# A change to a kernel

A Trainium2 kernel in Tile for eight cores. Each change is traced through the code before it is run; then its result is given, and at the end why.

## The inputs

From the reference program:

~~~python
D_MODEL = 1024
BATCH = 1
SEQ = 512
DEPTH = 1
N_ATTN_HEADS = 8
SUB_HEAD_DIM = 64
V_HEAD_DIM = 2 * SUB_HEAD_DIM
ATTN_WIDTH = N_ATTN_HEADS * V_HEAD_DIM
ROPE_THETA = 10000.0
Q_BLOCK = 128
LAMBDA_BASE = 0.8
LAMBDA_AMP = 0.6
LAMBDA_RATE = 0.3
LRU_WIDTH = 1024
LRU_BLOCKS = 8
LRU_BLOCK_DIM = LRU_WIDTH // LRU_BLOCKS
CONV_WIDTH = 4
CONV_PAD_LEFT = (CONV_WIDTH - 1) // 2
CONV_PAD_RIGHT = CONV_WIDTH - 1 - CONV_PAD_LEFT
LRU_C = 8.0
N_DIRECTIONS = 2
N_GATED_BRANCHES = 2
PROJ_WIDTH = 3 * ATTN_WIDTH + 2 * LRU_WIDTH + N_GATED_BRANCHES * D_MODEL
SPLIT_POINTS = (ATTN_WIDTH, 2 * ATTN_WIDTH, 3 * ATTN_WIDTH,
                3 * ATTN_WIDTH + LRU_WIDTH, 3 * ATTN_WIDTH + 2 * LRU_WIDTH)
N_GROUPS = 4
EXPERTS_PER_GROUP = 4
N_EXPERTS = N_GROUPS * EXPERTS_PER_GROUP
TOP_K_IN_GROUP = 2
EXPERT_HIDDEN = 512
TOKEN_BLOCK = 128
RMS_EPS = 1e-6
kernel_name = "hybrid_diffattn_rglru_hmoe_encoder"
~~~

The reference program's inputs, by name, type and shape, before any split over the cores:

~~~text
x: bfloat16 [1, 512, 1024]
norm1_gain: bfloat16 [1, 1024]
w_in: bfloat16 [1, 1024, 7168]
b_gates: bfloat16 [1, 2048]
q_norm_gain: bfloat16 [1, 64]
k_norm_gain: bfloat16 [1, 64]
lambda_q1: bfloat16 [1, 64]
lambda_k1: bfloat16 [1, 64]
lambda_q2: bfloat16 [1, 64]
lambda_k2: bfloat16 [1, 64]
attn_subln_gain: bfloat16 [1, 128]
w_attn_o: bfloat16 [1, 1024, 1024]
conv_w: bfloat16 [1, 4, 1024]
conv_b: bfloat16 [1, 1024]
lru_wa: bfloat16 [1, 2, 8, 128, 128]
lru_ba: bfloat16 [1, 2, 1024]
lru_wi: bfloat16 [1, 2, 8, 128, 128]
lru_bi: bfloat16 [1, 2, 1024]
lru_lambda: bfloat16 [1, 2, 1024]
w_lru_o: bfloat16 [1, 1024, 1024]
w_out: bfloat16 [1, 1024, 1024]
norm2_gain: bfloat16 [1, 1024]
w_group_router: bfloat16 [1, 1024, 4]
b_group_router: bfloat16 [1, 4]
w_expert_router: bfloat16 [1, 1024, 16]
b_expert_router: bfloat16 [1, 16]
w_expert_gate: bfloat16 [1, 16, 1024, 512]
w_expert_up: bfloat16 [1, 16, 1024, 512]
w_expert_down: bfloat16 [1, 16, 512, 1024]
~~~

## The kernel

This version passes the check below.

~~~python
import math
import numpy as np
import concourse.bass as bass
from concourse import mybir
F32 = mybir.dt.float32
F16 = mybir.dt.float16
BF = mybir.dt.bfloat16
I32 = mybir.dt.int32
ACT = mybir.ActivationFunctionType
ALU = mybir.AluOpType
AX = mybir.AxisListType
CORES = ("core_a", "core_b", "hbm")
GROUPS = [list(range(8))]
EPS = 1e-6
S = 512
C = 192
NS = 4 * C
HS = NS // 2
NT = NS // 128
D = 1024
def input_shard_spec():
    return {
        "lru_wa": (None, None, CORES, None, None),
        "lru_wi": (None, None, CORES, None, None),
        "lru_ba": (None, None, CORES),
        "lru_bi": (None, None, CORES),
        "lru_lambda": (None, None, CORES),
        "conv_w": (None, None, CORES),
        "conv_b": (None, CORES),
        "w_expert_gate": (None, None, None, ("core_b", "hbm")),
        "w_expert_up": (None, None, None, ("core_b", "hbm")),
        "w_expert_down": (None, None, ("core_b", "hbm"), None),
    }
def _tables():
    pos = np.arange(S, dtype=np.float32)
    inv = (10000.0 ** (-np.arange(0, 64, 2, dtype=np.float32) / 64)).astype(np.float32)
    ang = pos[:, None] * inv[None, :]
    cs = np.stack([np.cos(ang), np.sin(ang)]).astype(np.float32)
    return np.ascontiguousarray(cs.reshape(2, 4, 128, 32).transpose(2, 0, 1, 3))
def kernel(tc, ins, outs):
    nc = tc.nc
    V, A, P, T = nc.vector, nc.scalar, nc.gpsimd, nc.tensor
    out = outs[0]
    from contextlib import ExitStack
    with ExitStack() as st:
        sb = st.enter_context(tc.sbuf_pool(name="sb", bufs=1))
        psum = ExitStack()
        pp = psum.enter_context(tc.psum_pool(name="pp", bufs=8))
        front = ExitStack()
        fp = front.enter_context(tc.sbuf_pool(name="fp", bufs=1))
        wk = front.enter_context(tc.sbuf_pool(name="wk", bufs=2))
        def ps(dt=F32):
            return pp.tile([128, 512 if dt == F32 else 1024], dt, tag="ps", name="ps")
        pid = nc.sync.partition_id()
        vr1 = fp.tile([8, 128], BF, name="vr1")
        nc.scalar.dma_start(out=vr1[:], in_=ins["norm1_gain"][0].rearrange("(a b) -> a b", b=128))
        x_sb = fp.tile([128, 4, D], BF, tag="A8", name="x_sb")
        xin = ins["x"][0].rearrange("(t p) d -> p t d", p=128)
        for t in range(4):
            nc.sync.dma_start(out=x_sb[:, t, :], in_=xin[:, t, :])
        w_in = ins["w_in"][0]
        wq = fp.tile([128, 8, 8, 128], BF, tag="W", name="wq")
        def load_w(j):
            nc.sync.dma_start(
                out=wq[:, :, j, :],
                in_=w_in[:, bass.ds(pid * 128 + j * 1024, 128)].rearrange("(k p) n -> p k n", p=128),
            )
        id32 = sb.tile([128, 128], F32, name="id32")
        P.memset(id32[:], 0.0)
        P.affine_select(out=id32[:], in_=id32[:], compare_op=ALU.not_equal, fill=1.0, base=0, pattern=[[-1, 128]], channel_multiplier=1)
        idb = sb.tile([128, 128], BF, name="idb")
        P.memset(idb[:], 0.0)
        P.affine_select(out=idb[:], in_=idb[:], compare_op=ALU.not_equal, fill=1.0, base=0, pattern=[[-1, 128]], channel_multiplier=1)
        vr = fp.tile([16, 128], BF, name="vr")
        V.memset(vr[:], 0.0)
        pidg = nc.gpsimd.partition_id()
        lam_in = fp.tile([128, 6, 64], BF, name="lam_in")
        for i, n in enumerate(("q_norm_gain", "k_norm_gain")):
            nc.gpsimd.dma_start(out=lam_in[:, 4 + i, :], in_=ins[n][0].partition_broadcast(128))
        nc.gpsimd.dma_start(out=vr[0:4, :], in_=ins["conv_w"][0])
        nc.gpsimd.dma_start(out=vr[4:5, :], in_=ins["conv_b"][:, :])
        nc.gpsimd.dma_start(out=vr[5:7, :], in_=ins["lru_ba"][0])
        nc.gpsimd.dma_start(out=vr[7:9, :], in_=ins["lru_bi"][0])
        nc.gpsimd.dma_start(out=vr[9:11, :], in_=ins["lru_lambda"][0])
        bg = ins["b_gates"][0].rearrange("(a c) -> a c", a=2)
        nc.gpsimd.dma_start(out=vr[11:13, :], in_=bg[:, bass.ds(pidg * 128, 128)])
        nc.gpsimd.dma_start(out=vr[13:14, :], in_=ins["attn_subln_gain"][:, :])
        load_w(0)
        load_w(1)
        load_w(2)
        tabs = fp.tile([128, 2, 4, 32], F32, name="tabs")
        nc.sync.dma_start(out=tabs[:], in_=nc.inline_tensor(_tables(), name="ropetab")[:])
        load_w(3)
        lw = fp.tile([128, 2, 2, 128], BF, name="lw")
        nc.sync.dma_start(out=lw[:, 0], in_=ins["lru_wa"][0, :, 0].rearrange("d i o -> i d o"))
        nc.sync.dma_start(out=lw[:, 1], in_=ins["lru_wi"][0, :, 0].rearrange("d i o -> i d o"))
        load_w(4)
        load_w(5)
        load_w(6)
        for i, n in enumerate(("lambda_q1", "lambda_k1", "lambda_q2", "lambda_k2")):
            nc.sync.dma_start(out=lam_in[:, i, :], in_=ins[n][0].partition_broadcast(128))
        br = sb.tile([64, 20], BF, name="br")
        nc.sync.dma_start(out=br[:, 0:4], in_=ins["b_group_router"][0].partition_broadcast(64))
        nc.sync.dma_start(out=br[:, 4:20], in_=ins["b_expert_router"][0].partition_broadcast(64))
        x_own = sb.tile([64, D], BF, name="x_own")
        nc.sync.dma_start(out=x_own[:], in_=ins["x"][0, bass.ds(pid * 64, 64), :])
        n2g = sb.tile([128, 8], BF, name="n2g")
        nc.sync.dma_start(out=n2g[:], in_=ins["norm2_gain"][0].rearrange("(p k) -> p k", k=8))
        wr = sb.tile([128, 8, 20], BF, name="wr")
        nc.sync.dma_start(out=wr[:, :, 0:4], in_=ins["w_group_router"][0].rearrange("(p k) n -> p k n", k=8))
        nc.sync.dma_start(out=wr[:, :, 4:20], in_=ins["w_expert_router"][0].rearrange("(p k) n -> p k n", k=8))
        w_ao = sb.tile([128, 8, D], BF, name="w_ao")
        w_lo = sb.tile([128, 8, D], BF, name="w_lo")
        w_ou = sb.tile([128, 8, 8, 128], BF, name="w_ou")
        for w_sb, n in ((w_lo, "w_lru_o"), (w_ao, "w_attn_o")):
            src = ins[n][0].rearrange("(k p) n -> p k n", p=128)
            for h in range(2):
                nc.sync.dma_start(out=w_sb[:, 4 * h : 4 * h + 4], in_=src[:, 4 * h : 4 * h + 4])
        wg = sb.tile([128, 8, 8, 128], BF, name="wg")
        wu = sb.tile([128, 8, 8, 128], BF, name="wu")
        half = pid // 4
        def load_e(w_sb, n, h):
            src = ins[n][0].rearrange("(i a) (p k) n -> a p i k n", a=2, k=8)
            nc.sync.dma_start(out=w_sb[:, 2 * h : 2 * h + 2], in_=src[bass.ds(half, 1), :, 2 * h : 2 * h + 2].squeeze(0))
        for h in range(4):
            load_e(wg, "w_expert_gate", h)
        nc.scalar.preload_act_table_set("natural_log_exp_and_others")
        id16 = sb.tile([128, 128], F16, name="id16")
        V.tensor_copy(id16[:], id32[:])
        ones = sb.tile([128, 128], F32, name="ones")
        V.memset(ones[:], 1.0)
        eps_t = sb.tile([128, 1], F32, name="eps_t")
        V.memset(eps_t[:], EPS)
        tiny = sb.tile([128, 1], F32, name="tiny")
        V.memset(tiny[:], 1e-36)
        def rsqrt(dst, a, scale):
            pr = a.shape[0]
            A.activation(dst, a, ACT.Ln, bias=eps_t[:pr], scale=scale)
            return A.activation(dst, dst, ACT.Exp, scale=-0.5)
        def newton(y, a, scale):
            pr, n = a.shape
            g = wk.tile([128, 4], F32, tag="nwg", name="nwg")[:pr, :n]
            t = wk.tile([128, 4], F32, tag="nwt", name="nwt")[:pr, :n]
            V.tensor_scalar(g, a, -0.5 * scale, -0.5 * EPS, ALU.mult, ALU.add)
            V.tensor_tensor(t, y, y, ALU.mult)
            V.tensor_tensor(t, t, g, ALU.mult)
            V.scalar_tensor_tensor(y, t, 1.5, y, ALU.add, ALU.mult)
        ss = fp.tile([128, 4], F32, name="ss")
        xh = fp.tile([128, 8, S], F16, name="xh")
        xl = fp.tile([128, 8, S], F16, tag="B8", name="xl")
        def sumsq(t):
            junk = wk.tile([128, D], BF, tag="f", bufs=4, name="junk")
            A.activation(junk[:], x_sb[:, t, :], ACT.Square, accum_out=ss[:, t : t + 1])
        with tc.manual_schedule(engines={mybir.EngineType.Activation, mybir.EngineType.DVE, mybir.EngineType.PE}):
            pv = ps(BF)
            T.transpose(pv[:, 0:8], vr1[:], idb[0:8, 0:8])
            vg = fp.tile([128, 8], F32, name="vg")
            A.copy(vg[:], pv[:, 0:8])
            sumsq(0)
            sumsq(1)
            for k in range(8):
                p = ps(BF)
                for t in range(4):
                    T.transpose(p[:, t * 128 : t * 128 + 128], x_sb[:, t, k * 128 : k * 128 + 128], idb[:])
                A.activation(xh[:, k, :], p[:, 0:512], ACT.Copy, scale=vg[:, k : k + 1])
                V.scalar_tensor_tensor(xl[:, k, :], p[:, 0:512], vg[:, k : k + 1], xh[:, k, :], ALU.mult, ALU.subtract)
            sumsq(2)
            sumsq(3)
            rx = fp.tile([128, 4], F32, name="rx")
            rsqrt(rx[:], ss[:], 1.0 / D)
            newton(rx[:], ss[:], 1.0 / D)
        def proj_qk(t):
            p = ps()
            for k in range(8):
                for h, src in enumerate((xh, xl)):
                    T.matmul(p[:, 0:256], lhsT=src[:, k, t * 128 : t * 128 + 128], rhs=wq[:, k, 0:2, :].rearrange("p a b -> p (a b)"), start=(k == 0 and h == 0), stop=(k == 7 and h == 1))
            return p
        def proj_T(j):
            p = ps()
            for k in range(8):
                T.matmul(p[:], lhsT=wq[:, k, j, :], rhs=xh[:, k, :], start=(k == 0), stop=(k == 7))
            return p
        dg = fp.tile([128, 4, 128], F32, tag="dg", name="dg")
        for t in range(4):
            V.tensor_scalar(dg[:, t, :], id32[:], rx[:, t : t + 1], None, ALU.mult)
        ta = fp.tile([128, 4, 2, 2, 32], F32, name="ta")
        tb = fp.tile([128, 4, 2, 2, 32], F32, name="tb")
        gq = fp.tile([128, 2, 2, 32], F32, name="gq")
        P.tensor_scalar(gq[:, 0], lam_in[:, 4, :].rearrange("p (a b) -> p a b", a=2), 0.125, None, ALU.mult)
        P.tensor_copy(gq[:, 1], lam_in[:, 5, :].rearrange("p (a b) -> p a b", a=2))
        gqn = fp.tile([128, 2, 32], F32, name="gqn")
        P.tensor_scalar(gqn[:], gq[:, :, 1, :], -1.0, None, ALU.mult)
        for i in range(2):
            for h in range(2):
                P.tensor_tensor(ta[:, :, i, h, :], tabs[:, 0], gq[:, i, h, :].unsqueeze(1).to_broadcast([128, 4, 32]), ALU.mult)
                g = gq[:, i, 0, :] if h else gqn[:, i, :]
                P.tensor_tensor(tb[:, :, i, h, :], tabs[:, 1], g.unsqueeze(1).to_broadcast([128, 4, 32]), ALU.mult)
        vh = fp.tile([128, 4, 128], F16, name="vh")
        vl = fp.tile([128, 4, 128], F16, name="vl")
        ms = fp.tile([128, 4, 4], F32, name="ms")
        q0 = fp.tile([128, 4, 4, 64], F32, name="q0")
        QS = fp.tile([128, 4, 6, 128], F16, name="QS")
        fr = fp.tile([128, 4, 4], F32, name="fr")
        def norm(t, p):
            A.activation(q0[:, t].rearrange("p a b -> p (a b)"), p[:, 0:256], ACT.Copy, scale=rx[:, t : t + 1])
            sq = wk.tile([128, 4, 64], F32, name="sq")
            A.activation(sq[:].rearrange("p a b -> p (a b)"), p[:, 0:256], ACT.Square, scale=rx[:, t : t + 1])
            V.tensor_reduce(ms[:, t, :], sq[:], AX.X, ALU.add)
            return rsqrt(fr[:, t], ms[:, t, :], 1.0 / 64)
        def rope(t):
            newton(fr[:, t], ms[:, t, :], 1.0 / 64)
            qt = q0[:, t]
            V.tensor_tensor(qt, qt, fr[:, t].unsqueeze(2).to_broadcast([128, 4, 64]), ALU.mult)
            qv = qt.rearrange("p (i c) d -> p i c d", i=2)
            m1 = wk.tile([128, 2, 2, 64], F32, name="m1")
            m2 = wk.tile([128, 2, 2, 64], F32, name="m2")
            for h in range(2):
                for i in range(2):
                    P.tensor_tensor(m2[:, i, :, 32 * h : 32 * h + 32], qv[:, i, :, 32 - 32 * h : 64 - 32 * h], tb[:, t, i, h, :].unsqueeze(1).to_broadcast([128, 2, 32]), ALU.mult)
            V.tensor_tensor(m1[:], qv, ta[:, t].rearrange("p i a b -> p i (a b)").unsqueeze(2).to_broadcast([128, 2, 2, 64]), ALU.mult)
            V.tensor_tensor(m1[:], m1[:], m2[:], ALU.add)
            A.copy(QS[:, t, 0:2, 0:64], m1[:, 0])
            for c in range(2):
                P.tensor_copy(QS[:, t, 2 + c, :].rearrange("p (a b) -> p a b", a=2), m1[:, 1, c, :].unsqueeze(1).to_broadcast([128, 2, 64]))
            V.tensor_tensor(QS[:, t, 0:2, 64:128], m1[:, 0], QS[:, t, 0:2, 0:64], ALU.subtract)
            V.tensor_tensor(QS[:, t, 4:6, 0:64], m1[:, 1], QS[:, t, 2:4, 0:64], ALU.subtract)
            P.tensor_copy(QS[:, t, 4:6, 64:128], QS[:, t, 4:6, 0:64])
        logs = [norm(t, proj_qk(t)) for t in range(4)]
        pv2 = ps(BF)
        T.transpose(pv2[:, 0:16], vr[:], idb[0:16, 0:16])
        vc = fp.tile([128, 16], F32, name="vc")
        V.tensor_copy(vc[:], pv2[:, 0:16])
        cd = fp.tile([128, 4, 128], BF, name="cd")
        for j in range(4):
            P.tensor_scalar(cd[:, j, :], idb[:], vc[:, j : j + 1], None, ALU.mult)
        sp = fp.tile([128, 2], F32, name="sp")
        nl = fp.tile([128, 2], F32, name="nl")
        V.tensor_scalar(nl[:], vc[:, 9:11], -1.0, None, ALU.mult)
        al = fp.tile([128, 2], F32, name="al")
        V.tensor_tensor(al[:], nl[:], vc[:, 9:11], ALU.min)
        A.activation(sp[:], al[:], ACT.Exp)
        logs.append(A.activation(sp[:], sp[:], ACT.Ln, bias=1.0))
        pR = ps()
        T.matmul(pR[:], lhsT=ones[:], rhs=dg[:].rearrange("p a b -> p (a b)"), start=True, stop=True)
        with ExitStack() as after:
            for i in logs:
                after.enter_context(tc.issue_after(i.ins))
            pret = tc.keep_in_program_order(A.preload_act_table(ACT.Tanh))
        early = ExitStack()
        early.enter_context(tc.issue_after(pret.ins))
        R = fp.tile([128, S], F32, name="R")
        A.copy(R[:], pR[:])
        rope(0)
        lx = fp.tile([128, S + 3], F16, name="lx")
        V.memset(lx[:, 0:1], 0.0)
        V.memset(lx[:, S + 1 : S + 3], 0.0)
        pl = proj_T(3)
        V.tensor_tensor(lx[:, 1 : S + 1], pl[:], R[:], ALU.mult)
        V.scalar_tensor_tensor(sp[:], nl[:], 0.0, sp[:], ALU.max, ALU.add)
        sp4 = fp.tile([128, 2], F32, name="sp4")
        V.tensor_scalar(sp4[:], sp[:], 4.0, None, ALU.mult)
        sp4n = fp.tile([128, 2], F32, name="sp4n")
        V.tensor_scalar(sp4n[:], sp[:], -4.0, None, ALU.mult)
        hb = fp.tile([128, 8], F32, name="hb")
        V.tensor_scalar(hb[:, 0:8], vc[:, 5:13], 0.5, None, ALU.mult)
        pgate = [proj_T(5)]
        pvv = ps()
        def project_v(t):
            for k in range(8):
                for h, src in enumerate((xh, xl)):
                    T.matmul(pvv[:, t * 128 : t * 128 + 128], lhsT=src[:, k, t * 128 : t * 128 + 128], rhs=wq[:, k, 2, :], start=(k == 0 and h == 0), stop=(k == 7 and h == 1))
        project_v(0)
        project_v(1)
        pc = ps()
        for j in range(4):
            T.matmul(pc[:], lhsT=cd[:, j, :], rhs=lx[:, j : j + S], start=(j == 0), stop=(j == 3))
        xr = fp.tile([128, S], F16, name="xr")
        A.activation(xr[:], pc[:], ACT.Identity, bias=vc[:, 4:5])
        project_v(2)
        rope(1)
        rope(2)
        rope(3)
        lp = fp.tile([128, 2, 64], F32, name="lp")
        lamp = lam_in[:, 0:4, :].rearrange("p (a b) d -> p a b d", b=2)
        V.tensor_tensor(lp[:], lamp[:, :, 0, :], lamp[:, :, 1, :], ALU.mult)
        ls = fp.tile([128, 2], F32, name="ls")
        V.tensor_reduce(ls[:], lp[:], AX.X, ALU.add)
        le = fp.tile([128, 2], F32, name="le")
        A.activation(le[:], ls[:], ACT.Exp)
        lam_init = 0.8 - 0.6 * math.exp(-0.3 * 0)
        nlam = fp.tile([128, 1], F32, name="nlam")
        V.scalar_tensor_tensor(nlam[:], le[:, 1:2], -lam_init, le[:, 0:1], ALU.add, ALU.subtract)
        sg = fp.tile([128, 1], F32, name="sg")
        V.tensor_scalar(sg[:], vc[:, 13:14], 1.0 - lam_init, None, ALU.mult)
        LA = fp.tile([128, 4, S], F32, tag="A8", name="LA")
        LZ = fp.tile([128, 2, S], F32, name="LZ")
        ga = fp.tile([128, 8, 2, 64], F32, name="ga")
        def gate(i):
            gt = wk.tile([128, S], F32, tag="f", bufs=4, name="gt")
            V.tensor_tensor(gt[:], pgate[i][:], R[:], ALU.mult)
            ins_ = A.activation(gt[:], gt[:], ACT.Tanh, bias=hb[:, 6 + i : 7 + i], scale=0.5)
            P.tensor_scalar(ga[:, :, i, :], gt[:].rearrange("p (s f) -> p s f", s=8), 0.5, 0.5, ALU.mult, ALU.add)
            return ins_
        def recur(d):
            pa = ps()
            T.matmul(pa[:], lhsT=lw[:, 0, d, :], rhs=xr[:], start=True, stop=True)
            pi = ps()
            T.matmul(pi[:], lhsT=lw[:, 1, d, :], rhs=xr[:], start=True, stop=True)
            tha = wk.tile([128, S], F32, tag="f", bufs=4, name="tha")
            A.activation(tha[:], pa[:], ACT.Tanh, bias=hb[:, d : d + 1], scale=0.5)
            thi = wk.tile([128, S], F32, tag="f", bufs=4, name="thi")
            A.activation(thi[:], pi[:], ACT.Tanh, bias=hb[:, 2 + d : 3 + d], scale=0.5)
            A.activation(LA[:, d], tha[:], ACT.Exp, bias=sp4n[:, d : d + 1], scale=sp4n[:, d : d + 1])
            A.activation(LZ[:, d], tha[:], ACT.Tanh, bias=sp4[:, d : d + 1], scale=sp4[:, d : d + 1])
            a2 = wk.tile([128, S], F32, tag="f", bufs=4, name="a2")
            P.tensor_tensor(a2[:], LA[:, d], LA[:, d], ALU.mult)
            V.scalar_tensor_tensor(LA[:, 2 + d], thi[:], 1.0, xr[:], ALU.add, ALU.mult)
            V.scalar_tensor_tensor(LZ[:, d], a2[:], 1.0, LZ[:, d], ALU.add, ALU.mult)
        recur(0)
        gate(0)
        pg = proj_T(4)
        gg = fp.tile([128, S], F32, tag="dg", name="gg")
        V.tensor_tensor(gg[:], pg[:], R[:], ALU.mult)
        g2 = wk.tile([128, S], F32, tag="f", bufs=4, name="g2")
        P.tensor_tensor(g2[:], gg[:], gg[:], ALU.mult)
        recur(1)
        V.scalar_tensor_tensor(g2[:], g2[:], 1.0 / 0.044715, gg[:], ALU.add, ALU.mult)
        tg = A.activation(g2[:], g2[:], ACT.Tanh, scale=0.044715 * math.sqrt(2.0 / math.pi))
        pgate.append(proj_T(6))
        tgate = gate(1)
        QT = fp.tile([128, 6, S], F16, name="QT")
        for i in range(6):
            p = ps(F16)
            for t in range(4):
                T.transpose(p[:, t * 128 : t * 128 + 128], QS[:, t, i, :], id16[:])
            (A.copy if i % 2 else V.tensor_copy)(QT[:, i, :], p[:, 0:512])
        project_v(3)
        of = fp.tile([128, 4, 128], F32, name="of")
        V.tensor_tensor(of[:], pvv[:].rearrange("p (t d) -> p t d", t=4), rx[:].unsqueeze(2).to_broadcast([128, 4, 128]), ALU.mult)
        A.copy(vh[:].rearrange("p a b -> p (a b)"), of[:].rearrange("p a b -> p (a b)"))
        P.tensor_tensor(vl[:], of[:], vh[:], ALU.subtract)
        V.scalar_tensor_tensor(gg[:], g2[:], 1.0, gg[:], ALU.add, ALU.mult)
        early.close()
        with tc.issue_after(tg.ins), tc.issue_after(tgate.ins):
            pre = tc.keep_in_program_order(nc.scalar.preload_act_table_set("natural_log_exp_and_others"))
        def scores(qt):
            es = []
            sm = wk.tile([128, 2], F32, tag="sm", bufs=3, name="sm")
            for c in range(2):
                p = ps()
                for h in range(2):
                    T.matmul(p[:], lhsT=QT[:, c, qt * 128 : qt * 128 + 128], rhs=QT[:, 2 + 2 * h + c, :], start=(h == 0), stop=(h == 1))
                nm = wk.tile([128, 1], F32, tag="nm", bufs=4, name="nm")
                V.tensor_reduce(nm[:], p[:], AX.X, ALU.max, negate=True)
                e = wk.tile([128, S], F16, tag="e", bufs=6, name="e")
                A.activation(e[:], p[:], ACT.Exp, bias=nm[:], accum_out=sm[:, c : c + 1])
                es.append(e)
            return es, sm
        sy = fp.tile([128, 8, 2, 64], F16, name="sy")
        yy = fp.tile([128, S], F16, name="yy")
        mso = fp.tile([128, 4], F32, name="mso")
        ro = fp.tile([128, 4], F32, name="ro")
        poT = None
        PTs, rss = {}, {}
        def flip_e(qt):
            es, sm = st_[qt]
            p = ps(F16)
            for c in range(2):
                for kb in range(4):
                    T.transpose(p[:, c * 512 + kb * 128 : c * 512 + kb * 128 + 128], es[c][:, kb * 128 : kb * 128 + 128], id16[:])
            PT = wk.tile([128, 8, 128], F16, tag="PT", bufs=2, name="PT")
            V.tensor_copy(PT[:, 0:4].rearrange("p a b -> p (a b)"), p[:, 0:512])
            A.copy(PT[:, 4:8].rearrange("p a b -> p (a b)"), p[:, 512:1024])
            rs = wk.tile([128, 2], F32, tag="rs", bufs=4, name="rs")
            V.reciprocal(rs[:], sm[:])
            V.tensor_tensor(rs[:, 1:2], rs[:, 1:2], nlam[:], ALU.mult)
            PTs[qt], rss[qt] = PT, rs
        def values(qt):
            PT, rs = PTs[qt], rss[qt]
            po = ps()
            for c in range(2):
                for kb in range(4):
                    for h, v in enumerate((vh, vl)):
                        T.matmul(po[:, c * 128 : c * 128 + 128], lhsT=PT[:, c * 4 + kb, :], rhs=v[:, kb, :], start=(kb == 0 and h == 0), stop=(kb == 3 and h == 1))
            o0 = wk.tile([128, 128], F32, tag="o0", bufs=2, name="o0")
            A.activation(o0[:], po[:, 0:128], ACT.Copy, scale=rs[:, 0:1])
            V.scalar_tensor_tensor(of[:, qt, :], po[:, 128:256], rs[:, 1:2], o0[:], ALU.mult, ALU.add)
            oq = wk.tile([128, 128], F32, tag="oq", bufs=2, name="oq")
            A.activation(oq[:], of[:, qt, :], ACT.Square, accum_out=mso[:, qt : qt + 1])
            rsqrt(ro[:, qt : qt + 1], mso[:, qt : qt + 1], 1.0 / 128)
            V.tensor_scalar(of[:, qt, :], of[:, qt, :], ro[:, qt : qt + 1], None, ALU.mult)
        def a2a(dst, src, **kw):
            with tc.collective(replica_groups=GROUPS, shared_outs=[dst], sems=1) as cc:
                (recv,) = cc.sems
                inc = cc.remote_dma_broadcast_einops(dst, src, remote_sem=recv, **kw)
                cc.wait_inc(recv, inc, acquire=[dst])
        gr = sb.tile([128, 8, 128], F32, name="gr")
        yr_ = sb.tile([128, 8, 64], F16, name="yr_")
        sr = sb.tile([128, 8, 2, 64], F16, name="sr")
        order = ExitStack()
        order.enter_context(tc.issue_after(pre.ins))
        st_ = [scores(0)]
        LB = fp.tile([128, 2, S], F32, tag="B8", name="LB")
        st_.append(scores(1))
        w_or = fp.tile([128, 8, D], BF, tag="W", name="w_or")
        src = ins["w_out"][0].rearrange("(k p) n -> p k n", p=128)
        for h in range(2):
            nc.sync.dma_start(out=w_or[:, 4 * h : 4 * h + 4], in_=src[:, 4 * h : 4 * h + 4])
        for h in range(4):
            load_e(wu, "w_expert_up", h)
        selt = np.zeros((2, 4, 2, 128), np.float16)
        for b in range(2):
            for a in range(2):
                selt[a, 2 * b + a, b] = 1.0
        sel = sb.tile([4, 2, 128], F16, name="sel")
        nc.sync.dma_start(out=sel[:], in_=nc.inline_tensor(selt, name="seltab")[:][bass.ds(half, 1)].squeeze(0))
        cols = np.zeros((128, 2, 128), np.float16)
        for i in range(64):
            for h in range(2):
                cols[i, 0, h * 64 + i + 1 : h * 64 + 64] = 1.0
                cols[i, 1, h * 64 + i] = 1.0
        cst = sb.tile([128, 2, 128], F16, name="cst")
        nc.sync.dma_start(out=cst[:], in_=nc.inline_tensor(cols, name="coltab")[:])
        ldup, iidup = cst[0:64, 0, :], cst[0:64, 1, :]
        ihalf = sb.tile([64, 2, 128], F16, name="ihalf")
        V.memset(ihalf[:], 0.0)
        for h in range(2):
            V.tensor_copy(ihalf[:, h, 64 * h : 64 * h + 64], iidup[:, 0:64])
        rows = np.zeros((1, 32), np.float16)
        rows[0] = np.repeat(np.arange(4) * C, 8)
        base16 = sb.tile([1, 32], F16, name="base16")
        nc.sync.dma_start(out=base16[:], in_=nc.inline_tensor(rows, name="basetab")[:])
        kp = np.ones((4, 8), np.float32)
        kp[:, 0] = 0.0
        keep = sb.tile([128, 32], F32, name="keep")
        nc.sync.dma_start(out=keep[:], in_=nc.inline_tensor(kp.reshape(32), name="keeptab")[:].partition_broadcast(128))
        tk = np.arange(NS, dtype=np.float32).reshape(NT, 128).T.copy()
        tokid = sb.tile([128, NT], F32, name="tokid")
        nc.sync.dma_start(out=tokid[:], in_=nc.inline_tensor(tk, name="toktab")[:])
        ones16 = sb.tile([128, 128], F16, name="ones16")
        V.memset(ones16[:], 1.0)
        for k in range(8):
            P.tensor_copy(w_ou[:, k], w_or[:, k].rearrange("p (d j) -> p j d", j=8))
        def root(d):
            A.activation(LZ[:, d], LZ[:, d], ACT.Ln, bias=tiny[:], scale=1.0)
            A.activation(LZ[:, d], LZ[:, d], ACT.Exp, scale=0.5)
            V.tensor_tensor(LA[:, 2 + d], LA[:, 2 + d], LZ[:, d], ALU.mult)
            h, a_, u_ = LB[:, d], LA[:, d], LA[:, 2 + d]
            if d == 1:
                h, a_, u_ = h[:, ::-1], a_[:, ::-1], u_[:, ::-1]
            V.tensor_tensor_scan(h, a_, u_, 0.0, ALU.mult, ALU.add)
        def send_part(qt):
            p = ps()
            T.transpose(p[:, 0:128], of[:, qt, :], id32[:])
            pv_ = p[:, 0:128].rearrange("p (s f) -> p s f", s=2)
            s_ = slice(2 * qt, 2 * qt + 2)
            A.activation(sy[:, s_, 0, :], pv_, ACT.Copy, scale=sg[:])
            V.scalar_tensor_tensor(sy[:, s_, 1, :], pv_, sg[:], sy[:, s_, 0, :], ALU.mult, ALU.subtract)
        flip_e(0)
        st_.append(scores(2))
        root(0)
        flip_e(1)
        values(0)
        st_.append(scores(3))
        flip_e(2)
        values(1)
        root(1)
        send_part(0)
        flip_e(3)
        values(2)
        send_part(1)
        values(3)
        V.tensor_tensor(LB[:, 0], LB[:, 0], LB[:, 1], ALU.add)
        V.scalar_tensor_tensor(yy[:], LB[:, 0], 0.25, gg[:], ALU.mult, ALU.mult)
        a2a(gr[:], ga[:].rearrange("p s a f -> p s (a f)"), rearrange="R P S F -> S P R F")
        a2a(yr_[:], yy[:].rearrange("p (s f) -> p s f", s=8), rearrange="R P S F -> S P R F")
        send_part(2)
        send_part(3)
        a2a(sr[:].rearrange("p r h f -> p r (h f)"), sy[:].rearrange("p s h f -> p s (h f)"), rearrange="R P S F -> S P R F")
        order.close()
        front.close()
        sb = st.enter_context(tc.sbuf_pool(name="bp", bufs=1, reuse_waits="tile"))
        wk = st.enter_context(tc.sbuf_pool(name="wk2", bufs=2, reuse_waits="tile"))
        wd = sb.tile([128, 8, D], BF, name="wd")
        for h in range(2):
            V.tensor_copy(wd[0:1, 4 * h, 0:2], sr[0:1, 0, 1, 0:2])
        src = ins["w_expert_down"][0].rearrange("(i a) h d -> a h i d", a=2)
        for h in range(2):
            nc.sync.dma_start(out=wd[:, 4 * h : 4 * h + 4], in_=src[bass.ds(half, 1), :, 4 * h : 4 * h + 4].squeeze(0))
        zero16 = sb.tile([1, 128], F16, name="zero16")
        V.memset(zero16[:], 0.0)
        iota = sb.tile([128, NS], F16, name="iota")
        nc.sync.dma_start(out=iota[:], in_=nc.inline_tensor(np.arange(NS, dtype=np.float16), name="iotab")[:].partition_broadcast(128))
        sgt = np.zeros((4, 4, 128), np.float16)
        for g in range(4):
            sgt[g, g] = 1.0
        selg = sb.tile([4, 4, 128], F16, name="selg")
        nc.sync.dma_start(out=selg[:], in_=nc.inline_tensor(sgt, name="selgtab")[:])
        n2 = sb.tile([128, 8], F32, name="n2")
        V.tensor_copy(n2[:], n2g[:])
        wrf = sb.tile([128, 8, 20], F32, name="wrf")
        V.tensor_tensor(wrf[:], wr[:], n2[:].unsqueeze(2).to_broadcast([128, 8, 20]), ALU.mult)
        brf = sb.tile([64, 20], F32, name="brf")
        V.tensor_copy(brf[:], br[:])
        pao = [ps(), ps()]
        plo = ps()
        for m in range(8):
            for r in range(8):
                T.matmul(plo[:, m * 64 : m * 64 + 64], lhsT=w_lo[:, r, m * 128 : m * 128 + 128], rhs=yr_[:, r, :], start=(r == 0), stop=(r == 7))
        mg = sb.tile([128, 8, 64], F32, tag="mg", name="mg")
        mg2 = sb.tile([128, 8, 64], F32, tag="mg2", name="mg2")
        V.tensor_tensor(mg2[:], plo[:].rearrange("p (m f) -> p m f", m=8), gr[:, :, 64:128], ALU.mult)
        mh = sb.tile([128, 2, 8, 64], F16, name="mh")
        px = [ps(), ps()]
        for i in range(2):
            for j in range(4):
                T.matmul(px[i][:, j * 64 : j * 64 + 64], lhsT=x_own[:].rearrange("t (p j) -> t j p", j=8)[:, 4 * i + j, :], rhs=idb[0:64, 0:64], start=(j == 0), stop=False)
        def attn_o(q):
            for m in range(4 * q, 4 * q + 4):
                for r in range(8):
                    for h in range(2):
                        T.matmul(pao[q][:, m % 4 * 64 : m % 4 * 64 + 64], lhsT=w_ao[:, r, m * 128 : m * 128 + 128], rhs=sr[:, r, h, :], start=(r == 0 and h == 0), stop=(r == 7 and h == 1))
            s_ = slice(4 * q, 4 * q + 4)
            V.tensor_tensor(mg[:, s_], pao[q][:, 0:256].rearrange("p (m f) -> p m f", m=4), gr[:, s_, 0:64], ALU.mult)
            V.tensor_tensor(mg[:, s_], mg[:, s_], mg2[:, s_], ALU.add)
            A.copy(mh[:, 0, s_], mg[:, s_])
            V.tensor_tensor(mh[:, 1, s_], mg[:, s_], mh[:, 0, s_], ALU.subtract)
        def w_out(q, i):
            for j in range(4):
                for m in range(4 * q, 4 * q + 4):
                    for h in range(2):
                        T.matmul(px[i][:, j * 64 : j * 64 + 64], lhsT=w_ou[:, m, 4 * i + j, :], rhs=mh[:, h, m, :], start=False, stop=(j == 3 and m == 7 and h == 1))
        order = ExitStack()
        order.enter_context(tc.manual_schedule(engines={mybir.EngineType.Activation, mybir.EngineType.DVE, mybir.EngineType.PE}))
        attn_o(0)
        attn_o(1)
        w_out(0, 0)
        w_out(0, 1)
        x2 = sb.tile([128, 8, 64], F32, name="x2")
        x2q = sb.tile([128, 8, 64], F32, tag="mg2", name="x2q")
        xqs = sb.tile([128, 2, 64], F32, name="xqs")
        for i in range(2):
            w_out(1, i)
            s_ = slice(4 * i, 4 * i + 4)
            pv_ = px[i][:, 0:256].rearrange("p (j f) -> p j f", j=4)
            A.activation(x2q[:, s_], pv_, ACT.Square)
            V.tensor_copy(x2[:, s_], pv_)
            V.tensor_reduce(xqs[:, i], x2q[:, s_].rearrange("p j f -> p f j"), AX.X, ALU.add)
        x2g = sb.tile([128, 8, 64], F32, tag="mg", name="x2g")
        P.tensor_tensor(x2g[:], x2[:], n2[:].unsqueeze(2).to_broadcast([128, 8, 64]), ALU.mult)
        plg = ps()
        for j in range(8):
            T.matmul(plg[0:64, 0:20], lhsT=x2[:, j, :], rhs=wrf[:, j, :], start=(j == 0), stop=(j == 7))
        pn = ps()
        pn1 = ps()
        for i in range(2):
            T.matmul(pn1[0:64, 0:2], lhsT=xqs[:, i], rhs=ones[:, 0:2], start=(i == 0), stop=(i == 1))
        for i in range(2):
            T.matmul(pn[:, 0:64], lhsT=ones[:], rhs=xqs[:, i], start=(i == 0), stop=(i == 1))
        n1 = sb.tile([64, 1], F32, name="n1")
        rsqrt(n1[:], pn1[0:64, 0:1], 1.0 / D)
        nr = sb.tile([128, 64], F32, name="nr")
        rsqrt(nr[:], pn[:, 0:64], 1.0 / D)
        lg = sb.tile([64, 20], F32, name="lg")
        V.scalar_tensor_tensor(lg[:], plg[0:64, 0:20], n1[:], brf[:], ALU.mult, ALU.add)
        gmx = sb.tile([64, 1], F32, name="gmx")
        V.tensor_reduce(gmx[:], lg[:, 0:4], AX.X, ALU.max)
        gm = sb.tile([64, 4], F16, name="gm")
        V.tensor_scalar(gm[:], lg[:, 0:4], gmx[:], None, ALU.is_equal)
        h2 = sb.tile([128, 8, 64], BF, name="h2")
        V.tensor_tensor(h2[:], x2g[:], nr[:].unsqueeze(1).to_broadcast([128, 8, 64]), ALU.mult)
        psum.close()
        pp = st.enter_context(tc.psum_pool(name="pp2", bufs=1, reuse_waits="tile"))
        gp = [pp.tile([128, 512], F32, name=f"gp{i}") for i in range(2)]
        up = [pp.tile([128, 512], F32, name=f"up{i}") for i in range(2)]
        sm4 = [pp.tile([128, 512], F32, name=f"sm{i}") for i in range(4)]
        turn = [0]
        def ps(dt=F32):
            t_ = sm4[turn[0] % 4]
            turn[0] += 1
            return t_ if dt == F32 else t_.bitcast(dt)
        h2s = sb.tile([128, 8, 64], BF, name="h2s")
        gma = sb.tile([64, 8, 4], F16, name="gma")
        with tc.collective(replica_groups=GROUPS, shared_outs=[gma[:], h2s[:]], sems=2) as cc:
            s0, s1 = cc.sems
            i0 = cc.remote_dma_broadcast_einops(gma[:], gm[:], remote_sem=s0, repeat="R P F -> S P R F")
            i1 = cc.remote_dma_broadcast_einops(h2s[:], h2[:], remote_sem=s1, rearrange="R P S F -> S P R F")
            cc.wait_inc(s0, i0, acquire=[gma[:]])
            cc.wait_inc(s1, i1, acquire=[h2s[:]])
        ngm = sb.tile([64, 1], F32, name="ngm")
        V.tensor_scalar(ngm[:], gmx[:], -1.0, None, ALU.mult)
        ge = sb.tile([64, 4], F32, name="ge")
        gs = sb.tile([64, 1], F32, name="gs")
        A.activation(ge[:], lg[:, 0:4], ACT.Exp, bias=ngm[:], accum_out=gs[:])
        es = sb.tile([64, 4, 4], F32, name="es")
        V.tensor_tensor(es[:], lg[:, 4:20].rearrange("p (g e) -> p g e", g=4), gm[:].unsqueeze(2).to_broadcast([64, 4, 4]), ALU.mult)
        el = sb.tile([64, 4], F32, name="el")
        V.tensor_reduce(el[:], es[:].rearrange("p g e -> p e g"), AX.X, ALU.add)
        t1m = sb.tile([64, 1], F32, name="t1m")
        V.tensor_reduce(t1m[:], el[:], AX.X, ALU.max)
        k1 = sb.tile([64, 4], F32, name="k1")
        V.tensor_scalar(k1[:], el[:], t1m[:], None, ALU.is_equal)
        e2 = sb.tile([64, 4], F32, name="e2")
        V.scalar_tensor_tensor(e2[:], k1[:], -1e30, el[:], ALU.mult, ALU.add)
        t2m = sb.tile([64, 1], F32, name="t2m")
        V.tensor_reduce(t2m[:], e2[:], AX.X, ALU.max)
        k2 = sb.tile([64, 4], F32, name="k2")
        V.tensor_scalar(k2[:], e2[:], t2m[:], None, ALU.is_equal)
        dt = sb.tile([64, 1], F32, name="dt")
        V.tensor_tensor(dt[:], t2m[:], t1m[:], ALU.subtract)
        ex = sb.tile([64, 1], F32, name="ex")
        A.activation(ex[:], dt[:], ACT.Exp)
        x2t = sb.tile([64, 128, 8], F16, name="x2t")
        for h in range(2):
            p = ps()
            for j in range(4):
                T.transpose(p[0:64, j * 128 : j * 128 + 128], x2[:, 4 * h + j, :], id32[:])
            A.copy(x2t[:, :, 4 * h : 4 * h + 4], p[0:64, :].rearrange("p (j d) -> p d j", j=4))
        pk = ps()
        pkr = pk[:, 0:96].rearrange("p (a g r) -> p a g r", a=3, g=4)
        gmv = gma[:].rearrange("p r g -> p g r")
        T.matmul(pk[:, 0:32], lhsT=ones16[0:1, :], rhs=base16[0:1, :], start=True, stop=False)
        T.matmul(pk[:, 0:32], lhsT=ldup[:], rhs=gmv, start=False, stop=True)
        T.matmul(pk[:, 32:64], lhsT=ones16[0:64, :], rhs=gmv, start=True, stop=True)
        T.matmul(pk[:, 64:96], lhsT=iidup[:], rhs=gmv, start=True, stop=True)
        incl = sb.tile([128, 4, 8], F32, name="incl")
        sl1 = sb.tile([128, 4, 8], F32, name="sl1")
        mxg = sb.tile([128, 1], F32, name="mxg")
        ov = sb.tile([128, 1], F32, name="ov")
        sl = sb.tile([128, 4], F32, name="sl")
        dsl = sb.tile([128, 4], F32, name="dsl")
        gw = sb.tile([64, 1], F32, name="gw")
        w1 = sb.tile([64, 1], F32, name="w1")
        w2 = sb.tile([64, 1], F32, name="w2")
        c4 = sb.tile([64, 4], F32, name="c4")
        c4h = sb.tile([64, 4], F16, name="c4h")
        V.reciprocal(gw[:], gs[:])
        V.tensor_scalar(w1[:], ex[:], 1.0, None, ALU.add)
        V.tensor_tensor_scan(incl[:].rearrange("p g r -> p (g r)"), keep[:], pk[:, 32:64], 0.0, ALU.mult, ALU.add)
        V.reciprocal(w1[:], w1[:])
        V.tensor_tensor(sl1[:], incl[:], pkr[:, 1], ALU.subtract)
        V.tensor_reduce(mxg[:], incl[:, :, 7], AX.X, ALU.max)
        V.tensor_tensor(sl1[:], sl1[:], pkr[:, 0], ALU.add)
        V.tensor_tensor(w1[:], w1[:], gw[:], ALU.mult)
        V.tensor_tensor(sl1[:], sl1[:], pkr[:, 2], ALU.mult)
        V.tensor_scalar(ov[:], mxg[:], float(C), None, ALU.is_gt)
        for h in range(2):
            V.tensor_reduce(sl[64 * h : 64 * h + 64, :], sl1[64 * h : 64 * h + 64].rearrange("p g (t h) -> p h t g", h=2)[:, h], AX.X, ALU.add)
        V.tensor_tensor(w2[:], w1[:], ex[:], ALU.mult)
        V.tensor_tensor(dsl[:], tokid[:, 0:4], sl[:], ALU.subtract)
        V.tensor_scalar(c4[:], k1[:], w1[:], None, ALU.mult)
        V.scalar_tensor_tensor(sl[:], dsl[:], ov[:], sl[:], ALU.mult, ALU.add)
        V.scalar_tensor_tensor(c4h[:], k2[:], w2[:], c4[:], ALU.mult, ALU.add)
        Pm = sb.tile([128, 4, NS], F16, name="Pm")
        for h in range(2):
            for t in range(4):
                V.tensor_scalar(Pm[:, t, h * HS : h * HS + HS], iota[:, h * HS : h * HS + HS], sl[:, t : t + 1], None, ALU.is_equal)
        ri = sb.tile([1, 5], I32, name="ri")
        V.tensor_scalar(ri[0:1, 0:4], incl[0:1, :, 7], 1.0, float(C), ALU.max, ALU.min)
        V.tensor_copy(ri[0:1, 4:5], ov[0:1, :])
        c4a = sb.tile([64, 8, 4], F16, name="c4a")
        hs = sb.tile([128, 8, NS], BF, name="hs")
        x2r = sb.tile([64, 8, 128], F16, name="x2r")
        block = ExitStack()
        cc = block.enter_context(tc.collective(replica_groups=GROUPS, shared_outs=[c4a[:], hs[:], x2r[:]], sems=4))
        def send(i, dst, src, **kw):
            inc = cc.remote_dma_broadcast_einops(dst, src, remote_sem=cc.sems[i], **kw)
            cc.wait_inc(cc.sems[i], inc, acquire=[dst])
        send(0, c4a[:], c4h[:], repeat="R P F -> S P R F")
        h2k = sb.tile([128, 4, 128], BF, name="h2k")
        p = ps(BF)
        for t in range(4):
            T.transpose(p[:, t * 128 : t * 128 + 128], h2s[:, 2 * t : 2 * t + 2, :].rearrange("p r f -> p (r f)"), idb[:])
        A.copy(h2k[:].rearrange("p a b -> p (a b)"), p[:, 0:512])
        hso = [sb.tile([128, HS], BF, name=f"hso{h}") for h in range(2)]
        for h in range(2):
            for t in range(4):
                T.matmul(gp[h][:, 0:HS], lhsT=h2k[:, t, :], rhs=Pm[:, t, h * HS : h * HS + HS], start=(t == 0), stop=(t == 3))
            A.copy(hso[h][:], gp[h][:, 0:HS])
            send(1 + h, hs[:, :, h * HS : h * HS + HS], hso[h][:], repeat="R P F -> S P R F")
        send(3, x2r[:], x2t[:].rearrange("p d j -> p (d j)").rearrange("p (s f) -> p s f", s=8), rearrange="R P S F -> S P R F")
        block.close()
        dg = sb.tile([128, 4, 128], F16, name="dg")
        for t in range(4):
            P.tensor_scalar(dg[:, t, :], id16[:], sl[:, t : t + 1], None, ALU.mult)
        A.preload_act_table(ACT.Silu)
        p = ps()
        T.matmul(p[:, 0:32], lhsT=iidup[:], rhs=c4a[:].rearrange("p r e -> p (r e)"), start=True, stop=True)
        c4k = sb.tile([128, 4, 4], F16, name="c4k")
        gmk = sb.tile([128, 4, 4], F16, name="gmk")
        for c_, d_ in ((c4k, p[:, 0:32].rearrange("p (t h e) -> p h t e", h=2, e=4)), (gmk, pkr[:, 2].rearrange("p g (t h) -> p h t g", h=2))):
            for h in range(2):
                s_ = slice(64 * h, 64 * h + 64)
                V.tensor_copy(c_[s_], d_[s_, h])
        for d in gp + up:
            V.memset(d[:, 0:HS], 0.0)
        why = "the values are clamped to the bounds when they are written"
        _, wv = nc.values_load_multi_w_load_instructions(ri[0:1, 0:4], engines=[mybir.EngineType.PE], min_val=1, max_val=C, skip_runtime_bounds_check_because=why)
        for g in range(4):
            T.move_shape([T.shape_register(g)], [[(1, wv[g])]])
        regs = [T.shape_register(g) for g in range(4)]
        ovr = nc.values_load(ri[0:1, 4:5], engines=[mybir.EngineType.PE, mybir.EngineType.Activation, mybir.EngineType.DVE], min_val=0, max_val=1, skip_runtime_bounds_check_because=why)
        ovd = nc.values_load(ri[0:1, 4:5], engines=[mybir.EngineType.DVE], min_val=0, max_val=1, skip_runtime_bounds_check_because=why)
        hidf = sb.tile([128, 8, S], BF, tag="hf", name="hidf")
        ytf = w_lo[:].rearrange("p a b -> p (a b)")[:, 0 : 8 * S].rearrange("p (j s) -> p j s", j=8)
        gmb = sb.tile([128, S], BF, name="gmb")
        gms = sb.tile([4, S], F16, name="gms")
        def dense(q):
            for w, d in ((wg, gp[0]), (wu, up[0])):
                for k in range(8):
                    T.matmul(d[:], lhsT=w[:, q, k, :], rhs=hs[:, k, 0:S], start=(k == 0), stop=(k == 7))
            A.activation(hidf[:, q, :], gp[0][:], ACT.Silu)
            V.tensor_tensor(hidf[:, q, :], up[0][:], hidf[:, q, :], ALU.mult)
        with tc.If(ovr > 0):
            for q in range(6):
                dense(q)
        c4s = sb.tile([4, NS], F16, name="c4s")
        cb = sb.tile([128, 2, NS], BF, name="cb")
        for h in range(2):
            p = ps()
            s_ = slice(h * HS, h * HS + HS)
            for t in range(4):
                T.matmul(p[0:4, 0:HS], lhsT=c4k[:, t, :], rhs=Pm[:, t, s_], start=(t == 0), stop=(t == 3))
            A.copy(c4s[:, s_], p[0:4, 0:HS])
        for h in range(2):
            s_ = slice(h * HS, h * HS + HS)
            for b in range(2):
                p = ps()
                T.matmul(p[:, 0:HS], lhsT=sel[:, b, :], rhs=c4s[:, s_], start=True, stop=True)
                (A.copy if b else V.tensor_copy)(cb[:, b, s_], p[:, 0:HS])
        psl = ps()
        slr = sb.tile([128, S], F16, name="slr")
        PT = sb.tile([128, NT, S], F16, name="PT")
        for t in range(4):
            T.matmul(psl[:, t * 128 : t * 128 + 128], lhsT=ones16[:], rhs=dg[:, t, :], start=True, stop=True)
        hid = sb.tile([128, 2, NS], BF, name="hid")
        for h in range(2):
            s_ = slice(h * HS, h * HS + HS)
            for b in range(2):
                for w, d in ((wg, gp[h]), (wu, up[h])):
                    for i in range(2):
                        g = 2 * h + i
                        o_ = slice(i * C, i * C + C)
                        for k in range(8):
                            T.matmul(d[:, o_].shape_from_register(regs[g]), lhsT=w[:, 2 * g + b, k, :], rhs=hs[:, k, g * C : g * C + C].shape_from_register(regs[g]), start=(k == 0), stop=(k == 7))
                sg_ = wk.tile([128, HS], F32, tag="sg_", bufs=2, name="sg_")
                A.activation(sg_[:], gp[h][:, 0:HS], ACT.Silu)
                uu = wk.tile([128, HS], F32, tag="uu", bufs=2, name="uu")
                V.tensor_tensor(uu[:], sg_[:], cb[:, b, s_], ALU.mult)
                V.tensor_tensor(hid[:, b, s_], up[h][:, 0:HS], uu[:], ALU.mult)
                if h + b == 0:
                    A.copy(slr[:], psl[:])
                    for u in range(NT):
                        P.tensor_scalar(PT[:, u, :], slr[:], tokid[:, u : u + 1], None, ALU.is_equal)
                if 2 * h + b in (1, 2):
                    for d in sm4[2 * (2 * h + b) - 2 : 2 * (2 * h + b)]:
                        V.memset(d[:, 0:HS], 0.0)
        with tc.If(ovr > 0):
            for q in range(6, 8):
                dense(q)
            for t in range(4):
                T.matmul(sm4[0][0:4, :], lhsT=gmk[:, t, :], rhs=Pm[:, t, 0:S], start=(t == 0), stop=(t == 3))
            V.tensor_copy(gms[:], sm4[0][0:4, :])
            for q in range(8):
                if q % 2 == 0:
                    T.matmul(sm4[1][:], lhsT=selg[:, q // 2, :], rhs=gms[:], start=True, stop=True)
                    V.tensor_copy(gmb[:], sm4[1][:])
                V.tensor_tensor(hidf[:, q, :], hidf[:, q, :], cb[:, q % 2, 0:S], ALU.mult)
                V.tensor_tensor(hidf[:, q, :], hidf[:, q, :], gmb[:], ALU.mult)
            for j in range(8):
                for q in range(8):
                    T.matmul(sm4[j % 4][:], lhsT=wd[:, q, j * 128 : j * 128 + 128], rhs=hidf[:, q, :], start=(q == 0), stop=(q == 7))
                V.tensor_copy(ytf[:, j, :], sm4[j % 4][:])
        order.close()
        acc = [up[0], gp[0], sm4[0], sm4[1]]
        yt = [sb.tile([128, 8, C], BF, name=f"yt{g}") for g in range(4)]
        ys = sb.tile([128, NT, 128], BF, name="ys")
        yr = [sb.tile([128, 8, HS], BF, name=f"yr{h}") for h in range(2)]
        order = ExitStack()
        order.enter_context(tc.manual_schedule(engines={mybir.EngineType.PE}))
        n = 0
        block = ExitStack()
        cc = block.enter_context(tc.collective(replica_groups=GROUPS, shared_outs=[yr[0][:], yr[1][:]], sems=4))
        for g in range(4):
            for q in range(4):
                y_ = sm4[n % 4]
                for i in range(2):
                    j = 2 * q + i
                    for b in range(2):
                        T.matmul(y_[:, i * C : i * C + C].shape_from_register(regs[g]), lhsT=wd[:, 2 * g + b, j * 128 : j * 128 + 128], rhs=hid[:, b, g * C : g * C + C].shape_from_register(regs[g]), start=(b == 0), stop=(b == 1))
                (A.copy if n % 2 else V.tensor_copy)(yt[g][:, 2 * q : 2 * q + 2, :].rearrange("p j s -> p (j s)"), y_[:, 0:HS])
                n += 1
            w_ = min(C, S - g * C)
            if w_ > 0:
                with tc.If(ovd > 0):
                    V.tensor_copy(yt[g][:, :, 0:w_], ytf[:, :, g * C : g * C + w_])
            send(g, yr[g // 2][:, :, g % 2 * C : g % 2 * C + C], yt[g][:], rearrange="R P S F -> S P R F")
        block.close()
        def total(u):
            h, v = divmod(u, NT // 2)
            s_ = slice(v * 128, v * 128 + 128)
            pq = (gp[1], up[1])[h]
            for r in range(8):
                T.matmul(pq[:, s_], lhsT=yr[h][:, r, s_], rhs=idb[:], start=(r == 0), stop=(r == 7))
            (A.copy if u % 2 else V.tensor_copy)(ys[:, u, :], pq[:, s_])
        def place(u, t):
            T.matmul(acc[t][:, 0:128], lhsT=PT[:, u, t * 128 : t * 128 + 128], rhs=ys[:, u, :], start=False, stop=(u == NT - 1))
        for t in range(4):
            for h in range(2):
                T.matmul(acc[t][:, 0:128], lhsT=ihalf[:, h, :], rhs=x2r[:, 2 * t + h, :], start=(h == 0), stop=False)
        for u in range(NT - 2):
            total(u)
        for u in range(NT - 3):
            for t in range(4):
                place(u, t)
        for u in range(NT - 2, NT):
            total(u)
        for t in range(4):
            for u in range(NT - 3, NT):
                place(u, t)
        order.close()
        ft = sb.tile([128, 4, 128], BF, name="ft")
        fa = sb.tile([128, 4, 8, 128], BF, tag="hf", name="fa")
        with tc.collective(replica_groups=GROUPS, shared_outs=[fa[:]], sems=4) as cc:
            incs = []
            for t in range(4):
                (A.copy if t % 2 else V.tensor_copy)(ft[:, t, :], acc[t][:, 0:128])
                incs.append(cc.remote_dma_broadcast_einops(fa[:, t], ft[:, t], remote_sem=cc.sems[t], repeat="R p d -> S p R d"))
            for t in range(4):
                cc.wait_inc(cc.sems[t], incs[t], acquire=[fa[:, t]])
        for h in range(2):
            s_ = slice(2 * h, 2 * h + 2)
            nc.sync.dma_start(out=out[0].rearrange("(t p) d -> p t d", p=128)[:, s_], in_=fa[:, s_].rearrange("p t r d -> p t (r d)"))
~~~

## The check

Each version is built for the chip and then run in the instruction-level simulator with its race detector on. The run must end, and the outputs must be finite and agree with the reference within bounds. A version can fail by a data race, a semaphore race, a deadlock, NaN or inf, wrong values, a read of memory that it has not written, or a refusal by the build. The simulator fills memory that was never written with NaN and refuses most reads of bytes that still belong to an earlier tile. Tile gives a tile its slot at its first write; tiles of one tag take their slots in the order in which the code first writes them, while other ready work may be reordered; a deadlock over slots is found when the kernel is built.

## Change 1, to the kernel above

~~~diff
--- before.py
+++ after.py
@@ -1,6 +1,7 @@
 import math
 import numpy as np
 import concourse.bass as bass
+from concourse.libnrt import PhysicalAddress, get_dma_mask_from_physical, logical_to_physical_core_id
 from concourse import mybir
 F32 = mybir.dt.float32
 F16 = mybir.dt.float16
@@ -680,7 +681,9 @@
             send(1 + h, hs[:, :, h * HS : h * HS + HS], hso[h][:], repeat="R P F -> S P R F")
         send(3, x2r[:], x2t[:].rearrange("p d j -> p (d j)").rearrange("p (s f) -> p s f", s=8), rearrange="R P S F -> S P R F")
         block.close()
-        dg = sb.tile([128, 4, 128], F16, name="dg")
+        fa = sb.tile([128, 4, 8, 128], BF, name="fa")
+        P.memset(fa[:], 0.0)
+        dg = sb.tile([128, 4, 128], F16, tag="dg", name="dg")
         for t in range(4):
             P.tensor_scalar(dg[:, t, :], id16[:], sl[:, t : t + 1], None, ALU.mult)
         A.preload_act_table(ACT.Silu)
@@ -701,9 +704,9 @@
         regs = [T.shape_register(g) for g in range(4)]
         ovr = nc.values_load(ri[0:1, 4:5], engines=[mybir.EngineType.PE, mybir.EngineType.Activation, mybir.EngineType.DVE], min_val=0, max_val=1, skip_runtime_bounds_check_because=why)
         ovd = nc.values_load(ri[0:1, 4:5], engines=[mybir.EngineType.DVE], min_val=0, max_val=1, skip_runtime_bounds_check_because=why)
-        hidf = sb.tile([128, 8, S], BF, tag="hf", name="hidf")
+        hidf = w_lo[:].rearrange("p a b -> p (a b)")[:, 8 * S : 16 * S].rearrange("p (q s) -> p q s", q=8)
         ytf = w_lo[:].rearrange("p a b -> p (a b)")[:, 0 : 8 * S].rearrange("p (j s) -> p j s", j=8)
-        gmb = sb.tile([128, S], BF, name="gmb")
+        gmb = sb.tile([128, S], BF, tag="gmb", name="gmb")
         gms = sb.tile([4, S], F16, name="gms")
         def dense(q):
             for w, d in ((wg, gp[0]), (wu, up[0])):
@@ -729,7 +732,7 @@
                 T.matmul(p[:, 0:HS], lhsT=sel[:, b, :], rhs=c4s[:, s_], start=True, stop=True)
                 (A.copy if b else V.tensor_copy)(cb[:, b, s_], p[:, 0:HS])
         psl = ps()
-        slr = sb.tile([128, S], F16, name="slr")
+        slr = sb.tile([128, S], F16, tag="dg", name="slr")
         PT = sb.tile([128, NT, S], F16, name="PT")
         for t in range(4):
             T.matmul(psl[:, t * 128 : t * 128 + 128], lhsT=ones16[:], rhs=dg[:, t, :], start=True, stop=True)
@@ -819,15 +822,20 @@
             for u in range(NT - 3, NT):
                 place(u, t)
         order.close()
-        ft = sb.tile([128, 4, 128], BF, name="ft")
-        fa = sb.tile([128, 4, 8, 128], BF, tag="hf", name="fa")
+        ft = sb.tile([128, 4, 128], BF, tag="gmb", name="ft")
         with tc.collective(replica_groups=GROUPS, shared_outs=[fa[:]], sems=4) as cc:
-            incs = []
             for t in range(4):
                 (A.copy if t % 2 else V.tensor_copy)(ft[:, t, :], acc[t][:, 0:128])
-                incs.append(cc.remote_dma_broadcast_einops(fa[:, t], ft[:, t], remote_sem=cc.sems[t], repeat="R p d -> S p R d"))
-            for t in range(4):
-                cc.wait_inc(cc.sems[t], incs[t], acquire=[fa[:, t]])
+            for arm in tc.SwitchCoreId([mybir.EngineType.Pool]):
+                rank = arm.logical % 8
+                cores = [logical_to_physical_core_id(arm.logical - rank + r, arm.node_id_4) for r in range(8)]
+                to = PhysicalAddress.from_phys(cores[0])
+                masks = [get_dma_mask_from_physical(c, cores[0]) for c in cores]
+                for t in range(4):
+                    cc.remote_dma(fa[:, t, rank, :], ft[:, t, :], remote_sem=cc.sems[t], pid=to.pnc, routing_id=to.rid, dma_engine_mask=masks[rank])
+                if rank == 0:
+                    for t in range(4):
+                        cc.wait_inc(cc.sems[t], sum(m.bit_count() for m in masks), acquire=[fa[:, t]])
         for h in range(2):
             s_ = slice(2 * h, 2 * h + 2)
             nc.sync.dma_start(out=out[0].rearrange("(t p) d -> p t d", p=128)[:, s_], in_=fa[:, s_].rearrange("p t r d -> p t (r d)"))
~~~

### Trace

1. The hunks in order.
- The import adds three names from `concourse.libnrt`.
- After `block.close()` a new tile `fa` [128,4,8,128] BF is made in `bp` and zeroed by `P.memset`, and `dg` gets tag "dg".
- `hidf` leaves tag "hf" and becomes a view of `w_lo`, elements 8*S to 16*S. `gmb` gets tag "gmb".
- `slr` joins tag "dg".
- `ft` joins tag "gmb", and the late `fa` allocation goes.
- In the last collective, four broadcasts and four waits are replaced by a `SwitchCoreId` on Pool. Each core calls `remote_dma` four times towards `cores[0]`, and only rank 0 waits.

2. Does the `hidf` view fit, and is it free? `w_lo` is [128,8,1024], or 8192 elements per partition. With S=512, 8*S:16*S is 4096:8192, the upper half exactly. `ytf` is 0:4096, so the two do not overlap. The only other readers of `w_lo` are the `plo` matmuls with `lhsT=w_lo[:, r, ...]`, issued long before `dense`. The view keeps the tile, so the write-after-read edge is tracked. Shape [128,8,512] equals the old tile. All 8 rows of `hidf` are written by `dense(0..5)` and then `dense(6..7)`, before `wd` multiplies them. No byte is read unwritten, since both blocks are guarded by the same `ovr`.

3. Can tag "dg" with one slot deadlock? `dg` is 4*128*2 = 1024 bytes and `slr` is 512*2 = 1024 bytes. The first write of `dg` is by Pool, and its last readers are the four `psl` matmuls. `slr` is first written by `A.copy(slr[:], psl[:])` at h=0, b=0, and that copy needs those same matmuls. On PE, the `psl` matmuls stand before the expert loop, and nothing before them needs `slr`. The release of `dg` therefore comes before the write of `slr` on every schedule. The older `dg` tag is in pool `fp`, already closed.

4. Tag "gmb": `gmb` is 512*2 = 1024 bytes and `ft` is 4*128*2 = 1024 bytes. `gmb` is written and read only inside the second `tc.If(ovr > 0)`. `ft` is written from `acc[t]`, after `place`, which comes later on PE and Vector. On a core that does not take the branch, the block still ends before `ft`. The slot passes on without a cycle.

5. Space: the old pool had "hf" 8192, `dg` 1024, `slr` 1024, `gmb` 1024 and `ft` 1024. The new one has `fa` 8192, "dg" 1024 and "gmb" 1024. The sum falls by 2048 bytes, so space cannot be the refusal.

6. Is `P.memset(fa[:], 0.0)` legal and ordered? `fa` is in SBUF, and the Trainium skill's page on the GPSIMD engine lists memset for it and bars only PSUM. `fa` is in `shared_outs=[fa[:]]`, so the local write precedes the collective's claim on `fa`. The bytes come from a closed pool, the new pool `bp` has `reuse_waits="tile"`, and the memset is the first write, which carries that wait. The peers' writes arrive only under the collective's own handshake, whose code is not printed.

7. The sends, by hand. On rank 0, t=0 sends `ft[:, 0, :]` to `fa[:, 0, 0, :]`. On rank 3, t=2 sends `ft[:, 2, :]` to `fa[:, 2, 3, :]`. On rank 7, t=3 sends `ft[:, 3, :]` to `fa[:, 3, 7, :]`. Shapes are [128,128] on both sides. The 32 blocks are disjoint and fill all of rank 0's `fa`. In the old form `repeat="R p d -> S p R d"` put the sender's rank in the same place, so rank 0's layout is right.

8. Does the semaphore count close? `cc.sems[t]` on rank 0 receives from sender r under `masks[r]`. The wait asks for `sum(m.bit_count() for m in masks)`, the sum over all eight senders. If each engine in a mask posts one, only complete arrival of all eight meets it. The DMA page states that a DMA's completion is counted over participating engines and only the full count means landed. That this form increments once per mask bit is in unprinted code. Each t has its own semaphore, so another t cannot fill the count.

9. Can Pool block itself? On rank 0 the four sends precede the four waits in the arm, and other arms contain no wait. Of data, every sender needs only its own `ft`, written by Scalar and Vector before the switch. No cycle appears. The address names `PhysicalAddress`, `pnc` and `rid` are unprinted.

10. What do ranks 1 to 7 hold in `fa`? The removed loop had every core receive from eight senders, `incs.append(cc.remote_dma_broadcast_einops(fa[:, t], ...))`, with a wait on every core. Now every arm's destination is `to = PhysicalAddress.from_phys(cores[0])`. On rank 3, no line writes `fa` after the memset. Its own `ft` goes to rank 0 as well. So its `fa` is 0.0 over all 4096 elements per partition, which is finite and written.

11. What is done with those zeros? The last loop is outside any arm: `nc.sync.dma_start(out=out[0]..., in_=fa[:, s_]...)` runs on all eight cores. Rank 0 stores the full result; ranks 1 to 7 store 512 by 1024 zeros into their own `out`. `input_shard_spec` names no sharding of the output, and the earlier kernel gave each core the whole result, so `out` was replicated. Does the comparison look at every core's copy, or at one? The check says the outputs must agree, and its code is left out. If only the first copy is compared, the result is right. If all are, seven copies are zeros.

12. Weighing. Slots, the `w_lo` view, space and the count on rank 0 close by the lines quoted. Two matters remain: the zeros stored by seven cores, certain on every schedule and harmful if their copies are compared, and the unseen handshake of the point-to-point sends. The memset looks placed to keep the other cores' stores defined, which leaves a fair possibility that only core 0's copy counts. On the printed text, wrong finite values on ranks 1 to 7 is the likelier failure. The forecast is wrong values, with a substantial chance of a pass.

Verdict before the run: it gives wrong values (chance of passing: 45 in 100).

### Result

The version passed the check.

## Why change 1 passed

A near version was refused by the build:

~~~text
ValueError: Not enough space for pool "wk2" with 6 kb per partition, max_allocated=0 in MemoryType.SB. There was 0.8125 kb per partition left
Pool allocated at kernel.py:549
~~~

From that version to this one:

~~~diff
--- before.py
+++ after.py
@@ -705,5 +705,5 @@
         ovr = nc.values_load(ri[0:1, 4:5], engines=[mybir.EngineType.PE, mybir.EngineType.Activation, mybir.EngineType.DVE], min_val=0, max_val=1, skip_runtime_bounds_check_because=why)
         ovd = nc.values_load(ri[0:1, 4:5], engines=[mybir.EngineType.DVE], min_val=0, max_val=1, skip_runtime_bounds_check_because=why)
-        hidf = sb.tile([128, 8, S], BF, tag="hf", name="hidf")
+        hidf = w_lo[:].rearrange("p a b -> p (a b)")[:, 8 * S : 16 * S].rearrange("p (q s) -> p q s", q=8)
         ytf = w_lo[:].rearrange("p a b -> p (a b)")[:, 0 : 8 * S].rearrange("p (j s) -> p j s", j=8)
         gmb = sb.tile([128, S], BF, tag="gmb", name="gmb")
~~~

Space was the easiest place to break. `fa` is now its own 8 KiB tile, 4\*8\*128\*2 = 8192 bytes per partition, made before the expert block instead of sharing tag "hf" with `hidf`. If both are tiles of pool "bp", too little is left for pool "wk2". The near version differs only by keeping `hidf = sb.tile([128, 8, S], BF, tag="hf", name="hidf")`, another 8 KiB. The message gives 0.8125 KiB left for a pool "wk2" needing 6 KiB (`sg_` and `uu`, two buffers of 1536 bytes each).

The line `hidf = w_lo[:]...[:, 8 * S : 16 * S]` takes elements 4096 to 8191 of a tile already held by the outer pool, so 8.8125 KiB remain and 2.8125 after "wk2". It is safe because `ytf` uses elements 0 to 4095, and the only other readers of `w_lo`, the `plo` matmuls, come earlier and are tracked by Tile.

On rank 0 the wait inside the arm executes nothing; the store after the join waits for the largest announced count, and on the other seven cores the join pads the count up to it, so their stores do not hang. `P.memset(fa[:], 0.0)` gives the other seven cores defined bytes to store. The pass suggests, likely, that their zero copies are not compared; no line printed says so.

On a chip. No chip run of this version is shown, and a pass in the simulator leaves that open.

The trace in hindsight. Step 12 went wrong. Steps 10 and 11 correctly found that `to = PhysicalAddress.from_phys(cores[0])` sends everything to rank 0 and that ranks 1 to 7 store zeros, and left open whether those copies count; step 12 judged it likelier that they do. The code argued otherwise: `if rank == 0:` guards the waits and `P.memset(fa[:], 0.0)` makes the other stores defined, a design which suggests that one core's output is wanted. Step 12 noticed the memset and still ranked this reading second.

Step 9 also treated the waits as something Pool executes in order after the sends. By default `cc.wait_inc` itself holds no engine; later accesses of `fa` wait, and after the join they wait for the largest count over the arms. Its conclusion, no cycle, stands. Step 5's sum is right, 12 KiB falling to 10, but it does not say that the fall depends on the `hidf` view: with `hidf` as a tile the sum is 18 KiB. The fault named, zeros in seven outputs, is in the passing version and did not fail the check.

To carry over. When a change splits two tiles that shared a tag, add up what the pool holds with both and find the line that gives the second tile a home. When only one core gathers a result, see whether guards and memsets show that the other cores' copies are meant to be unused.
